# A change to a kernel

A Trainium2 kernel in Tile for eight cores. Each change is traced through the code before it is run; then its result is given, and at the end why.

## The inputs

From the reference program:

~~~python
D_MODEL = 2048
BATCH = 1
SEQ = 512
DEPTH = 1
HEAD_DIM = 128
N_Q_HEADS = 8
N_KV_HEADS = 2
Q_GROUP = N_Q_HEADS // N_KV_HEADS
ATTN_W = N_Q_HEADS * HEAD_DIM
KV_W = N_KV_HEADS * HEAD_DIM
Q_BLOCK = 128
ROPE_AXIS_DIM = HEAD_DIM // 2
ROPE_THETA = 10000.0
GRID_W = 64
CONV_W = D_MODEL // 2
CONV_K = 3
OFF_Q = 0
OFF_K = OFF_Q + ATTN_W
OFF_V = OFF_K + KV_W
OFF_CH = OFF_V + KV_W
OFF_CB = OFF_CH + CONV_W
OFF_CC = OFF_CB + CONV_W
OFF_GA = OFF_CC + CONV_W
OFF_GC = OFF_GA + D_MODEL
W_IN = OFF_GC + D_MODEL
PEER_HEADS = 8
PEER_N_KEYS = 128
PEER_N_EXPERTS = PEER_N_KEYS * PEER_N_KEYS
PEER_DK = 256
PEER_HALF = PEER_DK // 2
PEER_TOPK = 16
PEER_CHUNK = 128
PLE_DIM = 256
EPS = 1e-6
kernel_name = 'hybrid_gqa_shortconv_peer_encoder_block'
_drawn_inputs = setup_float32
def setup_float32(seed: int = 0) -> dict:
    key = jax.random.key(0)
    ks = jax.random.split(key, 20)
    f32 = jnp.float32
    nrm = lambda k, shape, s: jax.random.normal(k, shape, f32) * s
    gain = lambda k, shape: 1.0 + 0.05 * jax.random.normal(k, shape, f32)
    return {
        'x': nrm(ks[0], (BATCH, SEQ, D_MODEL), 1.0),
        'p': nrm(ks[1], (DEPTH, BATCH, SEQ, PLE_DIM), 1.0),
        'g_mix': gain(ks[2], (DEPTH, D_MODEL)),
        'w_in': nrm(ks[3], (DEPTH, D_MODEL, W_IN), D_MODEL ** -0.5),
        'g_q': gain(ks[4], (DEPTH, HEAD_DIM)),
        'g_k': gain(ks[5], (DEPTH, HEAD_DIM)),
        'conv_w': nrm(ks[6], (DEPTH, CONV_K, CONV_W), CONV_K ** -0.5),
        'w_attn_out': nrm(ks[7], (DEPTH, ATTN_W, D_MODEL), ATTN_W ** -0.5),
        'w_conv_out': nrm(ks[8], (DEPTH, CONV_W, D_MODEL), CONV_W ** -0.5),
        'w_out': nrm(ks[9], (DEPTH, D_MODEL, D_MODEL), D_MODEL ** -0.5),
        'g_ffn': gain(ks[10], (DEPTH, D_MODEL)),
        'w_peer_q': nrm(ks[11], (DEPTH, D_MODEL, PEER_HEADS * PEER_DK), D_MODEL ** -0.5),
        'peer_sub_keys': nrm(ks[12], (DEPTH, PEER_HEADS, 2, PEER_N_KEYS, PEER_HALF), PEER_HALF ** -0.5),
        'peer_u': nrm(ks[13], (DEPTH, PEER_N_EXPERTS, D_MODEL), D_MODEL ** -0.5),
        'peer_v': nrm(ks[14], (DEPTH, PEER_N_EXPERTS, D_MODEL), PEER_HEADS ** -0.5),
        'g_ple': gain(ks[15], (DEPTH, D_MODEL)),
        'w_ple': nrm(ks[16], (DEPTH, PLE_DIM, D_MODEL), PLE_DIM ** -0.5),
        'w_ple_gate': nrm(ks[17], (DEPTH, D_MODEL, D_MODEL), D_MODEL ** -0.5),
    }
def setup_float32(seed=0):
    import zlib
    import numpy as np
    out = dict(_drawn_inputs(seed))
    spreads = {}
    factors = {'g_q': 8.0, 'g_k': 7.56, 'g_ple': 6.606}
    for name, (base, spread) in spreads.items():
        noise = np.random.default_rng([zlib.crc32(name.encode()), seed]).standard_normal(out[name].shape)
        drawn = base * np.exp(spread * noise) if base else spread * noise
        out[name] = __import__('jax').numpy.asarray(drawn.astype(out[name].dtype))
    for name, factor in factors.items():
        out[name] = (out[name] * factor).astype(out[name].dtype)
    return out
def setup_inputs():
    return {k: jnp.asarray(v).astype(jnp.bfloat16) for k, v in setup_float32(0).items()}
~~~

## The kernel

This version passes the check below. Parts that the changes do not touch are left out, as marked.

~~~python
import contextlib
import numpy as np
import concourse.bass as bass
from concourse import mybir
from concourse.libnrt import PhysicalAddress
from concourse.replica_groups import get_dma_mask_from_physical, logical_to_physical_core_id
BF = mybir.dt.bfloat16
FP16 = mybir.dt.float16
F32 = mybir.dt.float32
U32 = mybir.dt.uint32
ALU = mybir.AluOpType
ACTF = mybir.ActivationFunctionType
AX = ("core_a", "core_b", "hbm")
GROUPS = [list(range(8))]
K = 1024
EPS = 1e-6
SEQ, D = 512, 2048
OFF_K, OFF_V, OFF_CH, OFF_CB, OFF_CC, OFF_GA, OFF_GC = 1024, 1280, 1536, 2560, 3584, 4608, 6656
def input_shard_spec():
    return {
        "p": (None, None, AX, None),
        "conv_w": (None, None, AX),
        "w_attn_out": (None, None, AX),
        "w_conv_out": (None, None, AX),
        "w_out": (None, AX, None),
        "w_peer_q": (None, None, AX),
        "peer_sub_keys": (None, AX, None, None, None),
        "peer_u": (None, AX, None),
        "peer_v": (None, AX, None),
    }
def _tables():
    inv = 10000.0 ** (-np.arange(0, 64, 2, dtype=np.float32) / 64.0)
    p = np.arange(128)
    row = np.stack([2 * i + p // 64 for i in range(4)], 1).astype(np.float32)
    ang = np.concatenate(
        [(row[:, :, None] * inv[None, None, :]).reshape(128, 128), (p % 64).astype(np.float32)[:, None] * inv[None, :]], 1
    )
    return np.concatenate([np.cos(ang), np.sin(ang)], axis=1).astype(np.float32)
def kernel(tc, ins, outs):
    nc = tc.nc
    out = outs[0]
    eye = np.concatenate([np.eye(128), np.tile(np.arange(128), (128, 1))], axis=1).astype(np.float16)
    eye_d = nc.inline_tensor(eye, name="eye")
    tab_d = nc.inline_tensor(_tables(), name="tables")
    tk = _tables().reshape(128, 2, 160)
# ... lines 46 to 59 left out
    own = nc.sync.snap(pid * 128)
    own2 = nc.sync.snap(pid * 256)
    tok = nc.sync.snap(pid * 64)
    st = contextlib.ExitStack()
    with st:
        st.enter_context(tc.manual_schedule(engines={mybir.EngineType.PE, mybir.EngineType.SP}))
        mem = st.enter_context(tc.tile_pool(name="mem", bufs=1))
        psp = st.enter_context(tc.tile_pool(name="psp", bufs=8, space=bass.MemoryType.PSUM))
        def T(name, shape, dt, off):
            return mem.tile(shape, dt, name=name, offset=int(off))
        nps = [0]
        def P(dt=F32):
            nps[0] += 1
            n = 512 if dt == F32 else 1024
            return psp.tile([128, n], dt, name=f"ps{nps[0]}", tag="bank")
        B0 = 192 * K
        c16 = T("c16", [128, 256], FP16, 98 * K)
        tabs = T("tabs", [128, 320], F32, 96 * K)
        identb = T("identb", [128, 128], BF, B0)
        halfb = T("halfb", [128, 128], BF, B0 + 512)
        iota = T("iota", [128, 128], FP16, B0 + 768)
        onesb = T("onesb", [128, 128], BF, B0 + 1024)
        identf2 = T("identf2", [128, 128], F32, B0 + 1536)
        gv = T("gv", [128, 64], F32, B0 + 2048)
        keysT = T("keysT", [128, 2, 128], F32, B0 + 2304)
        xoT = T("xoT", [128, 16, 64], BF, B0 + 3328)
        x1 = T("x1", [128, 16, 64], F32, B0 + 5376)
        small = B0 + 9472
        epst = T("epst", [128, 1], F32, small + 800)
        nc.gpsimd.memset(epst[:], EPS)
        mhalf = T("mhalf", [128, 1], F32, small + 768)
        nc.gpsimd.memset(mhalf[:], -0.5)
        def rsqrt(dst, src, shape):
            nc.gpsimd.tensor_tensor(out=dst, in0=src, in1=mhalf[:].to_broadcast(shape), op=ALU.pow)
        gr = T("gr", [64, 128], BF, small)
        nc.vector.memset(gr[:], 0.0)
        warm = T("warm", [128, 1], F32, small + 928)
        nc.scalar.activation(out=warm[:], in_=epst[:], func=ACTF.Sqrt)
        xts = []
        for i in range(4):
            t = T(f"x{i}", [128, D], BF, 40 * K + 4 * K * i)
            nc.sync.dma_start(out=t[:], in_=ins["x"][0, 128 * i : 128 * (i + 1), :])
            xts.append(t)
            if i == 0:
                nc.sync.dma_start(out=c16[:], in_=eye_d[:, :])
            if i == 1:
                for k, nm in enumerate(("g_mix", "g_ffn", "g_ple")):
                    nc.sync.dma_start(out=gr[16 * k : 16 * k + 16, :], in_=ins[nm][0].rearrange("(a b) -> a b", b=128))
                nc.sync.dma_start(out=gr[50:53, :], in_=ins["conv_w"][0])
        w_in = ins["w_in"][0].rearrange("(k p) n -> p k n", p=128)
        def load_w(name, off, cols, base):
            t = T(name, [128, 16, cols], BF, base)
            nc.sync.dma_start(out=t[:], in_=w_in[:, :, bass.ds(off, cols)])
            return t
        wga = load_w("wga", own2 + OFF_GA, 256, 24 * K)
        gqb = T("gqb", [128, 2, 128], BF, 101 * K)
        nc.sync.dma_start(out=gqb[:, 0, :], in_=ins["g_q"][0:1, :].to_broadcast([128, 128]))
        nc.sync.dma_start(out=gqb[:, 1, :], in_=ins["g_k"][0:1, :].to_broadcast([128, 128]))
        wkv = T("wkv", [128, 16, 256], BF, 0)
        for c, off in enumerate((kvo + OFF_K, kvo + OFF_V)):
            nc.sync.dma_start(out=wkv[:, :, 128 * c : 128 * (c + 1)], in_=w_in[:, :, bass.ds(off, 128)])
            if c == 0:
                tabk = T("tabk", [128, 128], F32, 109 * K)
                nc.sync.dma_start(out=tabk[:], in_=tabk_d[bass.ds(ktile, 1)].rearrange("a p f -> p (a f)"))
                nc.sync.dma_start(out=tabs[:], in_=tab_d[:, :])
        wq = load_w("wq", own, 128, 8 * K)
        wch = load_w("wch", own + OFF_CH, 128, 12 * K)
        wcc = load_w("wcc", own + OFF_CC, 128, 16 * K)
        wcb = load_w("wcb", own + OFF_CB, 128, 20 * K)
        nc.vector.memset(onesb[:], 1.0)
        identh = c16[:, 0:128]
        nc.gpsimd.tensor_copy(identb[:], identh)
        nc.gpsimd.tensor_copy(iota[:], c16[:, 128:256])
        gps = P(BF)
        nc.tensor.transpose(gps[:, 0:64], gr[:], identb[0:64, 0:64])
        identh2 = T("identh", [128, 128], FP16, B0 + 256)
        nc.gpsimd.tensor_copy(identh2[:], identh)
        nc.gpsimd.tensor_copy(identf2[:], identh)
        nc.gpsimd.tensor_scalar(out=halfb[:], in0=identh, scalar1=0.5, scalar2=None, op0=ALU.mult)
        gqk = T("gqk", [128, 2, 128], F32, 99 * K)
        gqs = T("gqs", [128, 2, 128], F32, 100 * K)
        nc.gpsimd.tensor_copy(gqk[:], gqb[:])
        gh = gqk[:].rearrange("p n (a h j) -> p (n a) h j", a=2, h=2)
        gsh = gqs[:].rearrange("p n (a h j) -> p (n a) h j", a=2, h=2)
        nc.gpsimd.tensor_scalar(out=gsh[:, :, 0, :], in0=gh[:, :, 1, :], scalar1=-1.0, scalar2=None, op0=ALU.mult)
        nc.gpsimd.tensor_copy(gsh[:, :, 1, :], gh[:, :, 0, :])
        ra = T("ra", [128, 4, 128], F32, 104 * K)
        rb = T("rb", [128, 4, 128], F32, 106 * K)
        rka = T("rka", [128, 1, 128], F32, 108 * K)
        rkb = T("rkb", [128, 1, 128], F32, 108 * K + 512)
        for dst, tb, g4, n, lo, nt in (
            (rka, tabk, gqk, 1, 0, 1), (rkb, tabk, gqs, 1, 64, 1), (ra, tabs, gqk, 0, 0, 4), (rb, tabs, gqs, 0, 160, 4),
        ):
            d5 = dst[:].rearrange("p i (a h j) -> p i a h j", a=2, h=2)
            g5 = g4[:, n, :].rearrange("p (a h j) -> p a h j", a=2, h=2)
            crow = tb[:, lo : lo + 32 * nt].rearrange("p (i j) -> p i j", j=32)
            ccol = tb[:, lo + 32 * nt : lo + 32 * nt + 32]
            for h in range(2):
                nc.gpsimd.tensor_tensor(
                    out=d5[:, :, 0, h, :], in0=crow, in1=g5[:, 0, h, :].unsqueeze(1).to_broadcast([128, nt, 32]),
                    op=ALU.mult,
                )
                nc.gpsimd.tensor_tensor(
                    out=d5[:, :, 1, h, :], in0=ccol.unsqueeze(1).to_broadcast([128, nt, 32]),
                    in1=g5[:, 1, h, :].unsqueeze(1).to_broadcast([128, nt, 32]), op=ALU.mult,
                )
        ssq = T("ssq", [128, 4, 2], F32, small + 256)
        rst = T("rst", [128, 4], F32, small + 288)
        hps = [P(FP16) for _ in range(8)]
        xns = [T(f"xn{i}", [128, D], FP16, 128 * K + 4 * K * i) for i in range(4)]
        def square(i):
            ca = 1152 if i == 3 else 1472
            nc.scalar.activation(out=xns[i][:, 0:ca], in_=xts[i][:, 0:ca], func=ACTF.Square, accum_out=ssq[:, i, 0:1])
            nc.vector.scalar_tensor_tensor(
                out=xns[i][:, ca:D], in0=xts[i][:, ca:D], scalar=1.0, in1=xts[i][:, ca:D], op0=ALU.mult, op1=ALU.mult,
                accum_out=ssq[:, i, 1:2],
            )
        def norm_stat(i):
            nc.vector.tensor_tensor(out=ssq[:, i, 0:1], in0=ssq[:, i, 0:1], in1=ssq[:, i, 1:2], op=ALU.add)
            nc.scalar.activation(
                out=ssq[:, i, 0:1], in_=ssq[:, i, 0:1], func=ACTF.Sqrt, scale=1.0 / D, bias=epst[:]
            )
        def norm_mult(i):
            nc.vector.reciprocal(rst[:, i : i + 1], ssq[:, i, 0:1])
            for cs in (slice(0, 1024), slice(1024, D)) if i == 3 else (slice(0, D),):
                nc.vector.tensor_scalar(
                    out=xns[i][:, cs], in0=xts[i][:, cs], scalar1=rst[:, i : i + 1], scalar2=None, op0=ALU.mult
                )
        def x_transposes(i):
            for dt in range(16):
                o = 256 * (dt % 4) + 128 * (i % 2)
                nc.tensor.transpose(
                    hps[4 * (i // 2) + dt // 4][:, o : o + 128], xns[i][:, 128 * dt : 128 * (dt + 1)], c16[:, 0:128]
                )
        hT = T("hT", [128, 16, 512], FP16, 144 * K)
        def h_evac(hf, on_act):
            for dt in range(16):
                o = 256 * (dt % 4)
                src = hps[4 * hf + dt // 4][:, o : o + 256]
                dst = hT[:, dt, 256 * hf : 256 * hf + 256]
                if dt in on_act:
                    nc.scalar.activation(out=dst, in_=src, func=ACTF.Copy, scale=gv[:, dt : dt + 1])
                else:
                    nc.vector.tensor_scalar(out=dst, in0=src, scalar1=gv[:, dt : dt + 1], scalar2=None, op0=ALU.mult)
        def zhalf(ps, w, c0, hf):
            for dt in range(16):
                nc.tensor.matmul(
                    ps[:, 256 * hf : 256 * hf + 256], lhsT=w[:, dt, c0 : c0 + 128],
                    rhs=hT[:, dt, 256 * hf : 256 * hf + 256], start=(hf == 0 and dt == 0), stop=(dt == 15),
                    skip_group_check=True,
                )
        square(0)
        norm_stat(0)
        square(1)
        norm_mult(0)
        x_transposes(0)
        nc.vector.tensor_copy(gv[:], gps[:, 0:64])
        norm_stat(1)
        square(2)
        norm_mult(1)
        x_transposes(1)
        norm_stat(2)
        square(3)
        norm_mult(2)
        h_evac(0, (1, 3, 5, 7, 9, 11, 13, 15))
        gap = [P(), P()]
        zhalf(gap[0], wga, 0, 0)
        x_transposes(2)
        norm_stat(3)
        norm_mult(3)
        x_transposes(3)
        zhalf(gap[1], wga, 128, 0)
        h_evac(1, (1, 3, 6, 8, 11, 13))
        zhalf(gap[0], wga, 0, 1)
        zhalf(gap[1], wga, 128, 1)
        identh = identh2
        def zcol(w, c0=0):
            ps = P()
            for dt in range(16):
                nc.tensor.matmul(
                    ps[:], lhsT=w[:, dt, c0 : c0 + 128], rhs=hT[:, dt, :], start=(dt == 0), stop=(dt == 15)
                )
            return ps
        def gate_tanh(nm, pss, off):
            res = []
            for ct, ps in enumerate(pss):
                sg = T(f"sg{nm}{ct}", [128, 512], F32, off + 2 * K * ct)
                nc.scalar.activation(out=sg[:], in_=ps[:], func=ACTF.Tanh, scale=0.5)
                res.append(sg)
            return res
        def evac(i, dst, src):
            if i % 2 == 0:
                nc.scalar.copy(dst, src)
            else:
                nc.vector.tensor_copy(dst, src)
        u_in = ins["peer_u"][0].rearrange("(i j) d -> i j d", j=128)
        UN = [40, 44, 24, 28]
        un, uT = [], []
        def load_un(e):
            t = T(f"un{e}", [128, D], BF, UN[e] * K)
            nc.sync.dma_start(out=t[:], in_=u_in[e])
            un.append(t)
        def transpose_un():
            e = len(uT)
            ut = T(f"uT{e}", [128, 16, 128], BF, 64 * K + 4 * K * e)
            for hh in range(2):
                ps = P(BF)
                for j in range(8):
                    dt = 8 * hh + j
                    nc.tensor.transpose(ps[:, 128 * j : 128 * (j + 1)], un[e][:, 128 * dt : 128 * (dt + 1)], identb[:])
                evac(0 if e else hh, ut[:, 8 * hh : 8 * hh + 8, :].rearrange("p a b -> p (a b)"), ps[:])
            uT.append(ut)
        qq = T("qq", [128, 4, 128], FP16, 116 * K)
        qkT = T("qkT", [128, 2, 512], FP16, 114 * K)
        qst = T("qst", [128, 5, 2], F32, small + 832)
        kvs = T("kvs", [128, 256], BF, 101 * K + 512)
        kva = T("kva", [128, 8, 256], BF, 160 * K)
        def norm_rope(ps, n, s0, sq, qn, t1, t2, a_tab, b_tab, dst):
            for k in range(n):
                nc.scalar.activation(
                    out=sq[:, k, :], in_=ps[:, 128 * k : 128 * k + 128], func=ACTF.Square,
                    accum_out=qst[:, s0 + k, 0:1],
                )
            nc.scalar.activation(
                out=qst[:, s0 : s0 + n, 0], in_=qst[:, s0 : s0 + n, 0], func=ACTF.Sqrt, scale=1.0 / 128.0, bias=epst[:]
            )
            nc.vector.reciprocal(qst[:, s0 : s0 + n, 1], qst[:, s0 : s0 + n, 0])
            for k in range(n):
                nc.vector.tensor_scalar(
                    out=qn[:, k, :], in0=ps[:, 128 * k : 128 * k + 128], scalar1=qst[:, s0 + k, 1:2], scalar2=None,
                    op0=ALU.mult,
                )
            nc.gpsimd.tensor_tensor(out=t1[:], in0=qn[:], in1=a_tab, op=ALU.mult)
            qnh = qn[:].rearrange("p n (a h j) -> p (n a) h j", a=2, h=2)
            t2h = t2[:].rearrange("p n (a h j) -> p (n a) h j", a=2, h=2)
            rbh = b_tab.rearrange("p n (a h j) -> p (n a) h j", a=2, h=2)
            for h in range(2):
                nc.vector.tensor_tensor(
                    out=t2h[:, :, h, :], in0=qnh[:, :, 1 - h, :], in1=rbh[:, :, h, :], op=ALU.mult
                )
            nc.vector.tensor_tensor(out=dst, in0=t1[:], in1=t2[:], op=ALU.add)
        kvp = P()
        for dt in range(16):
            nc.tensor.matmul(
                kvp[:, 0:256], lhsT=hT[:, dt, bass.ds(ptok, 128)], rhs=wkv[:, dt, :], start=(dt == 0), stop=(dt == 15)
            )
        nc.scalar.copy(kvs[:, 128:256], kvp[:, 128:256])
        norm_rope(
            kvp, 1, 4, T("ksq", [128, 1, 128], F32, 119 * K), T("kn", [128, 1, 128], F32, 119 * K + 512),
            T("kt1", [128, 1, 128], F32, 117 * K), T("kt2", [128, 1, 128], F32, 117 * K + 512), rka[:], rkb[:],
            kvs[:, 0:128].bitcast(FP16).unsqueeze(1),
        )
        with tc.collective(replica_groups=GROUPS, shared_outs=[kva[:]], sems=1) as cc:
            inc = cc.remote_dma_broadcast_einops(kva[:], kvs[:], remote_sem=cc.sems[0], repeat="R p f -> S p R f")
            cc.wait_inc(cc.sems[0], inc, acquire=[kva[:]])
        wgc = T("wgc", [128, 16, 256], BF, 32 * K)
        nc.gpsimd.tensor_copy(wgc[0:1, 0, 0:1], kvs[0:1, 0:1])
        nc.sync.dma_start(out=wgc[:], in_=w_in[:, :, bass.ds(own2 + OFF_GC, 256)])
        wao = T("wao", [128, 8, 256], BF, 56 * K)
        nc.sync.dma_start(out=wao[:], in_=ins["w_attn_out"][0].rearrange("(k p) n -> p k n", p=128))
        wco = T("wco", [128, 8, 256], BF, 60 * K)
        nc.sync.dma_start(out=wco[:], in_=ins["w_conv_out"][0].rearrange("(k p) n -> p k n", p=128))
        wo = T("wo", [128, 2, D], BF, 176 * K)
        nc.sync.dma_start(out=wo[:], in_=ins["w_out"][0].rearrange("(k p) n -> p k n", p=128))
        wpq = T("wpq", [128, 16, 256], BF, 184 * K)
        nc.sync.dma_start(out=wpq[:], in_=ins["w_peer_q"][0].rearrange("(k p) n -> p k n", p=128))
        keysn = T("keysn", [128, 2, 128], BF, 174 * K + 64)
        nc.sync.dma_start(out=keysn[:], in_=ins["peer_sub_keys"][0, 0].rearrange("a n c -> n a c"))
        xo = T("xo", [64, D], BF, 168 * K)
        nc.sync.dma_start(out=xo[:], in_=ins["x"][0, bass.ds(tok, 64), :])
        for hh in range(2):
            ps = P()
            for k in range(2):
                i = 2 * hh + k
                for dt in range(16):
                    nc.tensor.matmul(
                        ps[:, 128 * k : 128 * k + 128], lhsT=hT[:, dt, 128 * i : 128 * (i + 1)], rhs=wq[:, dt, :],
                        start=(k == 0 and dt == 0), stop=(dt == 15), skip_group_check=True,
                    )
            norm_rope(
                ps, 2, 2 * hh, T(f"sqk{hh}", [128, 2, 128], F32, 112 * K), T(f"qn{hh}", [128, 2, 128], F32, 113 * K),
                T(f"qt1{hh}", [128, 2, 128], F32, 118 * K), T(f"qt2{hh}", [128, 2, 128], F32, 102 * K),
                ra[:, 2 * hh : 2 * hh + 2, :], rb[:, 2 * hh : 2 * hh + 2, :], qq[:, 2 * hh : 2 * hh + 2, :],
            )
        sga = gate_tanh("a", gap, 120 * K)
        load_un(0)
        scale = float(128.0**-0.5)
        chs = T("chs", [128, 512], F32, 50 * K)
        cu = T("cu", [128, 520], F32, 172 * K)
        acc = T("acc", [128, 512], F32, 52 * K)
        cvT = T("cvT", [128, 512], BF, 49 * K)
        oT = T("oT", [128, 512], BF, 48 * K)
        nc.vector.memset(cu[:, 0:1], 0.0)
        nc.vector.memset(cu[:, 513:514], 0.0)
        pes = []
        def softmax(i):
            sp = P()
            nc.tensor.matmul(sp[:], lhsT=qkT[:, 0, 128 * i : 128 * (i + 1)], rhs=qkT[:, 1, :], start=True, stop=True)
            mx = T(f"mx{i}", [128, 4], F32, small + 320 + 32 * i)
            nc.vector.tensor_reduce(out=mx[:, 0:1], in_=sp[:], axis=mybir.AxisListType.X, op=ALU.max)
            nc.vector.tensor_scalar(out=mx[:, 1:2], in0=mx[:, 0:1], scalar1=-scale, scalar2=None, op0=ALU.mult)
            pe = T(f"pe{i}", [128, 512], FP16, 108 * K + K * i)
            nc.scalar.activation(
                out=pe[:], in_=sp[:], func=ACTF.Exp, bias=mx[:, 1:2], scale=scale, accum_out=mx[:, 2:3]
            )
            nc.vector.reciprocal(mx[:, 3:4], mx[:, 2:3])
            nc.vector.tensor_scalar(out=pe[:], in0=pe[:], scalar1=mx[:, 3:4], scalar2=None, op0=ALU.mult)
            pes.append(pe)
        def p_transpose(i):
            tp = P(FP16)
            for s in range(4):
                nc.tensor.transpose(tp[:, 128 * s : 128 * (s + 1)], pes[i][:, 128 * s : 128 * (s + 1)], identh[:])
            pT = T(f"pT{i}", [128, 4, 128], FP16, 104 * K + K * i)
            nc.vector.tensor_copy(pT[:].rearrange("p a b -> p (a b)"), tp[:, 0:512])
            return pT
        def o_part(i, pT):
            ops = P()
            for s in range(4):
                nc.tensor.matmul(ops[:, 0:128], lhsT=kva[:, bass.ds(pslot[s], 1), 128:256].rearrange("p a f -> p (a f)"), rhs=pT[:, s, :], start=(s == 0), stop=(s == 3))
            nc.scalar.copy(oT[:, 128 * i : 128 * (i + 1)], ops[:, 0:128])
        nc.scalar.copy(chs[:], zcol(wch)[:])
        for n in range(2):
            tp = P(FP16)
            for i in range(4):
                src = (
                    qq[:, i, :]
                    if n == 0
                    else kva[:, bass.ds(pslot[i], 1), 0:128].rearrange("p a f -> p (a f)").bitcast(FP16)
                )
                nc.tensor.transpose(tp[:, 128 * i : 128 * (i + 1)], src, identh[:])
            nc.vector.tensor_copy(qkT[:, n, :], tp[:, 0:512])
        ccp = P()
        for dt in range(16):
            if dt == 4:
                softmax(0)
            if dt == 8:
                softmax(1)
            nc.tensor.matmul(ccp[:], lhsT=wcc[:, dt, :], rhs=hT[:, dt, :], start=(dt == 0), stop=(dt == 15))
        softmax(2)
        softmax(3)
        nc.vector.tensor_tensor(out=cu[:, 1:513], in0=ccp[:], in1=chs[:], op=ALU.mult)
        nc.gpsimd.tensor_scalar(out=acc[:], in0=cu[:, 0:512], scalar1=gv[:, 50:51], scalar2=None, op0=ALU.mult)
        cbp = P()
        pts = []
        for dt in range(16):
            if dt in (2, 6, 10, 14):
                pts.append(p_transpose(dt // 4))
            nc.tensor.matmul(cbp[:], lhsT=wcb[:, dt, :], rhs=hT[:, dt, :], start=(dt == 0), stop=(dt == 15))
        for sc_ in (1, 2):
            nc.vector.scalar_tensor_tensor(
                out=acc[:], in0=cu[:, sc_ : sc_ + 512], scalar=gv[:, 50 + sc_ : 51 + sc_], in1=acc[:],
                op0=ALU.mult, op1=ALU.add,
            )
        for i in range(4):
            o_part(i, pts[i])
        nc.vector.tensor_tensor(out=cvT[:], in0=cbp[:], in1=acc[:], op=ALU.mult)
        cva = T("cva", [128, 8, 512], BF, 136 * K)
        oa = T("oa", [128, 8, 512], BF, 128 * K)
        with tc.collective(replica_groups=GROUPS, shared_outs=[cva[:], oa[:]], sems=2) as cc:
# ... lines 419 to 421 left out
            cc.wait_inc(cc.sems[1], inc, acquire=[oa[:]])
        sgc = gate_tanh("c", [zcol(wgc, 0), zcol(wgc, 128)], 124 * K)
        wpl = T("wpl", [128, 2, D], BF, 0)
        nc.gpsimd.tensor_copy(wpl[0:1, 0, 0:1], oT[0:1, 0:1])
        nc.sync.dma_start(out=wpl[:], in_=ins["w_ple"][0].rearrange("(k p) n -> p k n", p=128))
        po = T("po", [64, 256], BF, 8 * K)
        nc.sync.dma_start(out=po[:], in_=ins["p"][0, 0])
        NPE = 4
        for e in range(1, NPE):
# ... lines 431 to 439 left out
        ms, mt2 = [], []
        for ct in range(2):
            yc = P()
            for r in range(8):
                nc.tensor.matmul(
                    yc[:], lhsT=wco[:, r, 128 * ct : 128 * (ct + 1)], rhs=cva[:, r, :], start=(r == 0), stop=(r == 7)
                )
            t2 = T(f"mt2{ct}", [128, 512], F32, 112 * K + 2 * K * ct)
            nc.vector.scalar_tensor_tensor(
                out=t2[:], in0=sgc[ct][:], scalar=1.0, in1=yc[:], op0=ALU.add, op1=ALU.mult
            )
            mt2.append(t2)
        for ct in range(2):
            ya = P()
            for r in range(8):
                nc.tensor.matmul(
                    ya[:], lhsT=wao[:, r, 128 * ct : 128 * (ct + 1)], rhs=oa[:, r, :], start=(r == 0), stop=(r == 7)
                )
            t1 = T(f"mt1{ct}", [128, 512], F32, 108 * K + 2 * K * ct)
            nc.vector.scalar_tensor_tensor(
                out=t1[:], in0=sga[ct][:], scalar=1.0, in1=ya[:], op0=ALU.add, op1=ALU.mult
            )
            m = T(f"m{ct}", [128, 512], BF, 116 * K + K * ct)
            nc.vector.tensor_tensor(out=m[:], in0=t1[:], in1=mt2[ct][:], op=ALU.add)
            ms.append(m)
        transpose_un()
        WG = [(0, 4), (4, 4), (8, 4), (12, 2), (14, 2)]
        s2 = [T(f"s2_{g}", [128, 8, n, 64], BF, 144 * K + K * d0) for g, (d0, n) in enumerate(WG)]
        r2 = [T(f"r2_{g}", [128, 8, 64 * n], BF, 128 * K + K * d0) for g, (d0, n) in enumerate(WG)]
        x1g = T("x1g", [128, 16, 64], F32, 32 * K)
        sq1 = T("sq1", [128, 16, 64], BF, 36 * K)
        ple = T("ple", [128, 2, 512], F32, small + 2560)
        def ple_transposes():
            ptp = P(BF)
            for k in range(2):
                nc.tensor.transpose(ptp[:, 64 * k : 64 * (k + 1)], po[:, 128 * k : 128 * (k + 1)], identb[0:64, 0:64])
            pT2 = T("pT2", [128, 2, 64], BF, 8 * K + 512)
            nc.vector.tensor_copy(pT2[:].rearrange("p a b -> p (a b)"), ptp[:, 0:128])
            return pT2
        def ple_product(pT2, h):
            ps = P()
            for k in range(2):
                for q in range(4):
                    nc.tensor.matmul(
                        ps[32 * q : 32 * q + 32, :], lhsT=pT2[:, k, 32 * h : 32 * h + 32],
                        rhs=wpl[:, k, 512 * q : 512 * q + 512], start=(k == 0), stop=(k == 1), skip_group_check=True,
                    )
            nc.scalar.activation(out=ple[:, h, :], in_=ps[:], func=ACTF.Copy, scale=0.5)
        with tc.collective(replica_groups=GROUPS, shared_outs=[r[:] for r in r2], sems=len(WG)) as cc:
            for g, (d0, n) in enumerate(WG):
                for j in range(n):
                    dt = d0 + j
                    ps = P()
                    for ct in range(2):
                        nc.tensor.matmul(
                            ps[:], lhsT=wo[:, ct, 128 * dt : 128 * (dt + 1)], rhs=ms[ct][:], start=(ct == 0), stop=(ct == 1)
                        )
                    evac(j, s2[g][:, :, j, :], ps[:].rearrange("p (s t) -> p s t", t=64))
# ... lines 498 to 503 left out
            def x1_sum(g):
# ... lines 505 to 509 left out
                nc.tensor.matmul(
                    ps[:, 0:w], lhsT=identb[:], rhs=xoT[:, d0 : d0 + n, :].rearrange("p a t -> p (a t)"),
                    start=False, stop=True,
                )
                gs = slice(d0, d0 + n)
                nc.scalar.activation(out=sq1[:, gs, :].rearrange("p a t -> p (a t)"), in_=ps[:, 0:w], func=ACTF.Square)
                nc.vector.tensor_tensor(
                    out=x1g[:, gs, :], in0=ps[:, 0:w].rearrange("p (a t) -> p a t", t=64),
                    in1=gv[:, 16 + d0 : 16 + d0 + n].unsqueeze(2).to_broadcast([128, n, 64]), op=ALU.mult,
                )
                nc.vector.tensor_copy(x1[:, gs, :].rearrange("p a t -> p (a t)"), ps[:, 0:w])
            def x1_squares(g):
                d0, n = WG[g]
                for dt in range(d0, d0 + n):
                    nc.tensor.matmul(ssp[:, 0:64], lhsT=onesb[:], rhs=sq1[:, dt, :], start=(dt == 0), stop=(dt == 15))
            pT2 = ple_transposes()
            x1_sum(0)
            nc.scalar.activation(out=warm[:], in_=sq1[:, 0, 0:1], func=ACTF.Sqrt)
            x1_sum(1)
            ple_product(pT2, 0)
# ... lines 530 to 537 left out
            x1_squares(4)
        rs1 = T("rs1", [128, 64], F32, small + 512)
        nc.scalar.activation(out=rs1[:], in_=ssp[:, 0:64], func=ACTF.Sqrt, scale=1.0 / D, bias=epst[:])
        nc.vector.reciprocal(rs1[:], rs1[:])
        h2o = T("h2o", [128, 16, 64], FP16, 54 * K)
        for k in range(4):
            ks = slice(4 * k, 4 * k + 4)
            nc.vector.tensor_tensor(
                out=h2o[:, ks, :], in0=x1g[:, ks, :], in1=rs1[:].unsqueeze(1).to_broadcast([128, 4, 64]), op=ALU.mult
            )
        h2 = [T(f"h2_{k}", [128, 8, 256], FP16, 144 * K + 4 * K * k) for k in range(4)]
        with tc.collective(replica_groups=GROUPS, shared_outs=[h[:] for h in h2], sems=4) as cc:
            for k in range(4):
# ... lines 551 to 557 left out
        def h2k(dt):
            return h2[dt // 4][:, :, 64 * (dt % 4) : 64 * (dt % 4) + 64]
        for e in range(NPE, 16):
            ut = T(f"uT{e}", [128, 16, 128], BF, 64 * K + 4 * K * e)
            nc.sync.dma_start_transpose(out=ut[:], in_=u_in[e])
            uT.append(ut)
        pqs = T("pqs", [128, 2, 512], F32, 172 * K)
        pqp = [P(), P()]
# ... lines 566 to 574 left out
        def u_tile():
            e = len(hid)
            hd = T(f"hid{e}", [128, 512], BF, 176 * K + K * e)
            ps = P()
            for dt in range(16):
                nc.tensor.matmul(ps[:], lhsT=uT[e][:, dt, :], rhs=h2k(dt), start=(dt == 0), stop=(dt == 15))
            nc.scalar.activation(out=hd[:], in_=ps[:], func=ACTF.Gelu)
            hid.append(hd)
        u_tile()
        sc = T("sc", [128, 4, 2, 128], F32, 160 * K)
        sc2 = T("sc2", [128, 4, 2, 128], F32, 164 * K)
        for i in range(4):
            ps = P()
            for a in range(2):
                nc.tensor.matmul(
                    ps[:, 128 * a : 128 * (a + 1)], lhsT=pqs[:, a, 128 * i : 128 * (i + 1)], rhs=keysT[:, a, :],
                    start=(a == 0), stop=True, skip_group_check=True,
                )
            nc.scalar.copy(sc[:, i, :, :].rearrange("p a b -> p (a b)"), ps[:, 0:256])
        for e in range(1, 4):
            u_tile()
        iota8 = T("iota8", [128, 128, 8], FP16, 76 * K)
        nc.gpsimd.tensor_copy(iota8[:], iota[:].unsqueeze(2).to_broadcast([128, 128, 8]))
        for e in range(4, 7):
            u_tile()
        NEG = -3.0e38
# ... lines 601 to 615 left out
        for i in range(4):
            nc.vector.tensor_tensor(
                out=cand[:, i, :].rearrange("p (a b) -> p a b", b=16),
                in0=sv[:, i, 0, :].unsqueeze(2).to_broadcast([128, 16, 16]),
                in1=sv[:, i, 1, :].unsqueeze(1).to_broadcast([128, 16, 16]), op=ALU.add,
            )
            nc.vector.max(tv[:, i, 0:8], cand[:, i, :])
# ... lines 623 to 625 left out
            nc.vector.max_index(tp[:, i, 8:16], tv[:, i, 8:16], cand2[:, i, :])
        pk = T("pk", [128, 4, 3, 16], FP16, 170 * K)
        tau = T("tau", [128, 2, 4, 16], U32, 170 * K + 512)
        taf = T("taf", [128, 2, 4, 16], F32, 171 * K)
        nc.vector.tensor_scalar(out=tau[:, 0], in0=tp[:], scalar1=4, scalar2=None, op0=ALU.logical_shift_right)
        nc.vector.tensor_scalar(out=tau[:, 1], in0=tp[:], scalar1=15, scalar2=None, op0=ALU.bitwise_and)
        nc.vector.tensor_copy(taf[:].rearrange("p a b c -> p (a b c)"), tau[:].rearrange("p a b c -> p (a b c)"))
        eq = T("eq", [128, 4, 16, 16], F32, 136 * K)
        for a in range(2):
# ... lines 635 to 639 left out
            nc.vector.tensor_tensor(
                out=eq[:], in0=eq[:], in1=sif[:, :, a, :].unsqueeze(2).to_broadcast([128, 4, 16, 16]), op=ALU.mult
            )
            with nc.allow_low_precision("integers below 128 are exact in fp16"):
                nc.vector.tensor_reduce(out=pk[:, :, a, :], in_=eq[:], axis=mybir.AxisListType.X, op=ALU.add)
        ex = T("ex", [128, 4, 16], F32, 171 * K + 512)
        es = T("es", [128, 8], F32, 171 * K + 768)
        nc.vector.tensor_tensor(
            out=ex[:], in0=tv[:], in1=tv[:, :, 0:1].to_broadcast([128, 4, 16]), op=ALU.subtract
        )
        nc.scalar.activation(out=ex[:], in_=ex[:], func=ACTF.Exp)
        nc.vector.tensor_reduce(out=es[:, 0:4], in_=ex[:], axis=mybir.AxisListType.X, op=ALU.add)
        nc.vector.reciprocal(es[:, 4:8], es[:, 0:4])
        nc.vector.tensor_tensor(
            out=pk[:, :, 2, :], in0=ex[:], in1=es[:, 4:8].unsqueeze(2).to_broadcast([128, 4, 16]), op=ALU.mult
        )
        kp = P(FP16)
        for i in range(4):
            nc.tensor.transpose(
                kp[0:48, 128 * i : 128 * (i + 1)], pk[:, i].rearrange("p a b -> p (a b)"), identh[:]
            )
        pkT = T("pkT", [48, 512], FP16, small + 1024)
        nc.vector.tensor_copy(pkT[:], kp[0:48, 0:512])
        dpool = st.enter_context(tc.tile_pool(name="dpk", bufs=1, space=bass.MemoryType.DRAM))
        pkd = dpool.tile([3, 8, 16, 64], FP16, name="pkd")
        it = T("it", [128, 3, 64], FP16, small + 2048)
        mark = T("mark", [1, 16], FP16, small + 960)
        nc.vector.tensor_copy(mark[:], pk[0:1, 0, 0, :])
# ... lines 668 to 730 left out
        VG = [[(0, 4), (4, 4), (8, 4), (12, 4)], [(0, 4), (4, 4), (8, 4), (12, 2), (14, 2)]]
# ... lines 732 to 803 left out
        def gate_logits(h, g):
# ... lines 805 to 813 left out
            for dt in range(d0, d0 + n):
                for q in range(4):
# ... lines 816 to 819 left out
                    )
        def x2_transposes(h, xp, ks):
            for k in ks:
                nc.tensor.transpose(
                    xp[:, 128 * k : 128 * k + 128], x2[h][:, k].rearrange("p q t -> p (q t)"), identf2[:]
                )
            nc.scalar.copy(xnf[h][:, 128 * ks[0] : 128 * ks[-1] + 128], xp[:, 128 * ks[0] : 128 * ks[-1] + 128])
# ... lines 827 to 852 left out
        def store_half(h):
            w = 512 // NC7[h]
            with tc.If(pid == 0):
                for c in range(NC7[h]):
                    for q in range(4):
                        nc.sync.dma_start(
                            out=ov[h, q][:, :, w * c : w * c + w], in_=fa[h][c][32 * q : 32 * q + 32, :, :]
                        )
        def e6(h, gs):
            return tc.collective(replica_groups=GROUPS, shared_outs=[r6[h][g][:] for g in gs], sems=len(gs))
# ... lines 863 to 900 left out
~~~

## The check

Each version is built for the chip and then run in the instruction-level simulator with its race detector on. The run must end, and the outputs must be finite and agree with the reference within bounds. A version can fail by a data race, a semaphore race, a deadlock, NaN or inf, wrong values, a read of memory that it has not written, or a refusal by the build. The simulator fills memory that was never written with NaN and refuses most reads of bytes that still belong to an earlier tile. Tile gives a tile its slot at its first write; tiles of one tag take their slots in the order in which the code first writes them, while other ready work may be reordered; a deadlock over slots is found when the kernel is built.

## Change 1, to the kernel above

~~~diff
--- before.py
+++ after.py
@@ -95,23 +95,27 @@
         nc.vector.memset(gr[:], 0.0)
         warm = T("warm", [128, 1], F32, small + 928)
         nc.scalar.activation(out=warm[:], in_=epst[:], func=ACTF.Sqrt)
-        xts = []
-        for i in range(4):
-            t = T(f"x{i}", [128, D], BF, 40 * K + 4 * K * i)
-            nc.sync.dma_start(out=t[:], in_=ins["x"][0, 128 * i : 128 * (i + 1), :])
-            xts.append(t)
-            if i == 0:
-                nc.sync.dma_start(out=c16[:], in_=eye_d[:, :])
-            if i == 1:
-                for k, nm in enumerate(("g_mix", "g_ffn", "g_ple")):
-                    nc.sync.dma_start(out=gr[16 * k : 16 * k + 16, :], in_=ins[nm][0].rearrange("(a b) -> a b", b=128))
-                nc.sync.dma_start(out=gr[50:53, :], in_=ins["conv_w"][0])
+        nc.sync.dma_start(out=c16[:], in_=eye_d[:, :])
+        for k, nm in enumerate(("g_mix", "g_ffn", "g_ple")):
+            nc.sync.dma_start(out=gr[16 * k : 16 * k + 16, :], in_=ins[nm][0].rearrange("(a b) -> a b", b=128))
+        nc.sync.dma_start(out=gr[50:53, :], in_=ins["conv_w"][0])
+        xT = T("xT", [128, 16, 512], BF, 128 * K)
+        def load_xT(q):
+            nc.sync.dma_start_transpose(out=xT[:, 4 * q : 4 * q + 4, :], in_=ins["x"][0, :, 512 * q : 512 * q + 512])
         w_in = ins["w_in"][0].rearrange("(k p) n -> p k n", p=128)
         def load_w(name, off, cols, base):
             t = T(name, [128, 16, cols], BF, base)
             nc.sync.dma_start(out=t[:], in_=w_in[:, :, bass.ds(off, cols)])
             return t
-        wga = load_w("wga", own2 + OFF_GA, 256, 24 * K)
+        wga = T("wga", [128, 16, 256], BF, 24 * K)
+        def load_wga(hf):
+            ks = slice(8 * hf, 8 * hf + 8)
+            nc.sync.dma_start(out=wga[:, ks, :], in_=w_in[:, ks, bass.ds(own2 + OFF_GA, 256)])
+        load_xT(0)
+        load_wga(0)
+        for q in range(1, 4):
+            load_xT(q)
+        load_wga(1)
         gqb = T("gqb", [128, 2, 128], BF, 101 * K)
         nc.sync.dma_start(out=gqb[:, 0, :], in_=ins["g_q"][0:1, :].to_broadcast([128, 128]))
         nc.sync.dma_start(out=gqb[:, 1, :], in_=ins["g_k"][0:1, :].to_broadcast([128, 128]))
@@ -163,75 +167,58 @@
                     out=d5[:, :, 1, h, :], in0=ccol.unsqueeze(1).to_broadcast([128, nt, 32]),
                     in1=g5[:, 1, h, :].unsqueeze(1).to_broadcast([128, nt, 32]), op=ALU.mult,
                 )
-        ssq = T("ssq", [128, 4, 2], F32, small + 256)
-        rst = T("rst", [128, 4], F32, small + 288)
-        hps = [P(FP16) for _ in range(8)]
-        xns = [T(f"xn{i}", [128, D], FP16, 128 * K + 4 * K * i) for i in range(4)]
-        def square(i):
-            ca = 1152 if i == 3 else 1472
-            nc.scalar.activation(out=xns[i][:, 0:ca], in_=xts[i][:, 0:ca], func=ACTF.Square, accum_out=ssq[:, i, 0:1])
-            nc.vector.scalar_tensor_tensor(
-                out=xns[i][:, ca:D], in0=xts[i][:, ca:D], scalar=1.0, in1=xts[i][:, ca:D], op0=ALU.mult, op1=ALU.mult,
-                accum_out=ssq[:, i, 1:2],
-            )
-        def norm_stat(i):
-            nc.vector.tensor_tensor(out=ssq[:, i, 0:1], in0=ssq[:, i, 0:1], in1=ssq[:, i, 1:2], op=ALU.add)
-            nc.scalar.activation(
-                out=ssq[:, i, 0:1], in_=ssq[:, i, 0:1], func=ACTF.Sqrt, scale=1.0 / D, bias=epst[:]
-            )
-        def norm_mult(i):
-            nc.vector.reciprocal(rst[:, i : i + 1], ssq[:, i, 0:1])
-            for cs in (slice(0, 1024), slice(1024, D)) if i == 3 else (slice(0, D),):
+        sqx = T("sqx", [128, 16, 512], BF, 40 * K)
+        wgah = T("wgah", [128, 16, 256], FP16, 32 * K)
+        rx = T("rx", [128, 512], F32, 56 * K)
+        rx16 = T("rx16", [128, 512], FP16, 58 * K)
+        hT = T("hT", [128, 16, 512], FP16, 144 * K)
+        nc.vector.tensor_copy(gv[:], gps[:, 0:64])
+        ssx = P()
+        gap = [P(), P()]
+        def gate_weights(ks):
+            for dt in ks:
                 nc.vector.tensor_scalar(
-                    out=xns[i][:, cs], in0=xts[i][:, cs], scalar1=rst[:, i : i + 1], scalar2=None, op0=ALU.mult
-                )
-        def x_transposes(i):
-            for dt in range(16):
-                o = 256 * (dt % 4) + 128 * (i % 2)
-                nc.tensor.transpose(
-                    hps[4 * (i // 2) + dt // 4][:, o : o + 128], xns[i][:, 128 * dt : 128 * (dt + 1)], c16[:, 0:128]
-                )
-        hT = T("hT", [128, 16, 512], FP16, 144 * K)
-        def h_evac(hf, on_act):
-            for dt in range(16):
-                o = 256 * (dt % 4)
-                src = hps[4 * hf + dt // 4][:, o : o + 256]
-                dst = hT[:, dt, 256 * hf : 256 * hf + 256]
-                if dt in on_act:
-                    nc.scalar.activation(out=dst, in_=src, func=ACTF.Copy, scale=gv[:, dt : dt + 1])
-                else:
-                    nc.vector.tensor_scalar(out=dst, in0=src, scalar1=gv[:, dt : dt + 1], scalar2=None, op0=ALU.mult)
-        def zhalf(ps, w, c0, hf):
-            for dt in range(16):
-                nc.tensor.matmul(
-                    ps[:, 256 * hf : 256 * hf + 256], lhsT=w[:, dt, c0 : c0 + 128],
-                    rhs=hT[:, dt, 256 * hf : 256 * hf + 256], start=(hf == 0 and dt == 0), stop=(dt == 15),
-                    skip_group_check=True,
-                )
-        square(0)
-        norm_stat(0)
-        square(1)
-        norm_mult(0)
-        x_transposes(0)
-        nc.vector.tensor_copy(gv[:], gps[:, 0:64])
-        norm_stat(1)
-        square(2)
-        norm_mult(1)
-        x_transposes(1)
-        norm_stat(2)
-        square(3)
-        norm_mult(2)
-        h_evac(0, (1, 3, 5, 7, 9, 11, 13, 15))
-        gap = [P(), P()]
-        zhalf(gap[0], wga, 0, 0)
-        x_transposes(2)
-        norm_stat(3)
-        norm_mult(3)
-        x_transposes(3)
-        zhalf(gap[1], wga, 128, 0)
-        h_evac(1, (1, 3, 6, 8, 11, 13))
-        zhalf(gap[0], wga, 0, 1)
-        zhalf(gap[1], wga, 128, 1)
+                    out=wgah[:, dt, :], in0=wga[:, dt, :], scalar1=gv[:, dt : dt + 1], scalar2=None, op0=ALU.mult
+                )
+        def squares(q):
+            a, b = slice(4 * q, 4 * q + 2), slice(4 * q + 2, 4 * q + 4)
+            nc.scalar.activation(out=sqx[:, a, :], in_=xT[:, a, :], func=ACTF.Square)
+            nc.vector.tensor_tensor(out=sqx[:, b, :], in0=xT[:, b, :], in1=xT[:, b, :], op=ALU.mult)
+        def square_sums(q):
+            for dt in range(4 * q, 4 * q + 4):
+                nc.tensor.matmul(ssx[:], lhsT=onesb[:], rhs=sqx[:, dt, :], start=(dt == 0), stop=(dt == 15))
+        def gate_product(q):
+            for dt in range(4 * q, 4 * q + 4):
+                for ct in range(2):
+                    nc.tensor.matmul(
+                        gap[ct][:], lhsT=wgah[:, dt, 128 * ct : 128 * ct + 128], rhs=xT[:, dt, :],
+                        start=(dt == 0), stop=(dt == 15),
+                    )
+        squares(0)
+        square_sums(0)
+        gate_weights(range(0, 8))
+        gate_product(0)
+        squares(1)
+        gate_product(1)
+        square_sums(1)
+        squares(2)
+        square_sums(2)
+        squares(3)
+        square_sums(3)
+        nc.scalar.activation(out=rx[:], in_=ssx[:], func=ACTF.Sqrt, scale=1.0 / D, bias=epst[:])
+        nc.vector.reciprocal(rx[:], rx[:])
+        nc.vector.tensor_copy(rx16[:], rx[:])
+        gate_weights(range(8, 16))
+        gate_product(2)
+        gate_product(3)
+        for dt in range(16):
+            nc.vector.tensor_tensor(out=hT[:, dt, :], in0=xT[:, dt, :], in1=rx16[:], op=ALU.mult)
+            if dt % 2 == 0:
+                nc.vector.tensor_scalar(
+                    out=hT[:, dt, :], in0=hT[:, dt, :], scalar1=gv[:, dt : dt + 1], scalar2=None, op0=ALU.mult
+                )
+            else:
+                nc.scalar.activation(out=hT[:, dt, :], in_=hT[:, dt, :], func=ACTF.Copy, scale=gv[:, dt : dt + 1])
         identh = identh2
         def zcol(w, c0=0):
             ps = P()
@@ -341,7 +328,12 @@
                 T(f"qt1{hh}", [128, 2, 128], F32, 118 * K), T(f"qt2{hh}", [128, 2, 128], F32, 102 * K),
                 ra[:, 2 * hh : 2 * hh + 2, :], rb[:, 2 * hh : 2 * hh + 2, :], qq[:, 2 * hh : 2 * hh + 2, :],
             )
-        sga = gate_tanh("a", gap, 120 * K)
+        gas = []
+        for ct in range(2):
+            t = T(f"gas{ct}", [128, 512], F32, 120 * K + 2 * K * ct)
+            nc.vector.tensor_tensor(out=t[:], in0=gap[ct][:], in1=rx[:], op=ALU.mult)
+            gas.append(t)
+        sga = gate_tanh("a", gas, 120 * K)
         load_un(0)
         scale = float(128.0**-0.5)
         chs = T("chs", [128, 512], F32, 50 * K)
~~~

### Trace

1. The diff, hunk by hunk.
 - Hunk 1 removes the four `x{i}` loads at 40K to 56K. The `c16` and `gr` loads move first. It adds `xT` (BF, 16 KiB, 128K to 144K), filled by four `dma_start_transpose`, and splits the `wga` load into two halves of the dt index.
 - Hunk 2 removes `ssq`, `rst`, eight `hps` banks, `xns` and `zhalf`. It adds `sqx` (40K to 56K), `wgah` (32K to 40K), `rx` (56K to 58K), `rx16` (58K to 59K) and bank `ssx`; `gap[0]` and `gap[1]` become unnormalised products, and `hT` is formed from `xT`.
 - Hunk 3 adds `gas0` and `gas1`, F32, at `120 * K + 2 * K * ct`. It multiplies `gap` by `rx` into them and passes `gas` to `gate_tanh("a", gas, 120 * K)`.

2. Transposed loads. For q=0 the source `ins["x"][0, :, 0:512]` is 512 tokens by 512 features, and the destination `xT[:, 0:4, :]` is 128 by 4 by 512. Feature 128*j + p goes to partition p, block j. The kept `uT` load has the same form: `u_in[e]`, 128 by 2048, into `[128, 16, 128]`. The dtype is 2 bytes, the target is SBUF and the issuer is SP, all of which the Trainium skill's DMA page requires of a transpose. For q=3 the blocks are 12 to 15 and the features 1536 to 2047. All 16 blocks are filled.

3. `wga` halves. `ks = slice(0, 8)`, then `slice(8, 16)`. `gate_weights(range(0, 8))` reads the first half and `range(8, 16)` the second, so every `wgah[:, dt, :]` is written before `gate_product` reads that dt. `gate_product(0)` and `(1)` use dt 0 to 7; `(2)` and `(3)` come after the second `gate_weights`. No unwritten read.

4. `gv` and `onesb`. `nc.vector.tensor_copy(gv[:], gps[:, 0:64])` stands before the first `gate_weights`; `gps` comes from the `gr` transpose, whose `identb` is copied from `c16`. `onesb` is memset before `square_sums`. Both are closed by those earlier lines.

5. Accumulation. `square_sums` opens `ssx` at dt=0 and stops at dt=15, with `gate_product` between. Does a start in one group clear another's bits? `ssx`, `gap[0]` and `gap[1]` are three tiles of tag "bank", one bank each, and a start clears only its own bank. In `gate_product`, dt=0 starts each `gap[ct]` once, a middle trip (dt=7) adds, and dt=15 stops. Sound.

6. Bank count. The code writes `gps`, `ssx`, `gap0`, `gap1`, `kvp` and two query banks, seven live at most, and then `zcol(wch)` takes an eighth. `gps` ends at the `gv` copy, `ssx` at the Sqrt, and the `gap` banks at the `gas` multiplies, which need only `gap` and `rx`. No bank cycle appears here.

7. Arithmetic. `ssx` holds the sum of squares on all 128 partitions, since `onesb` is all ones; `rx` becomes 1/sqrt(sum/D + eps), one value per token column. The gate product is g times w times x, and `gap * rx` restores the norm. `hT` is `xT * rx16` and then times `gv`. Fp16 rounding of `rx16` is small. The values would match.

8. Operands. `gas` has one PSUM input, `gap`, and one SBUF input, `rx`, so VectorE takes at most one from PSUM. `wgah` FP16 against `xT` BF mixes two 2-byte dtypes; the old `zhalf` multiplied `wga` BF by `hT` FP16 in the passing kernel. Nothing illegal shows.

9. Reuse of `wgah` and `sqx` bytes. `wgc` at 32K to 40K has its first write in `nc.gpsimd.tensor_copy(wgc[0:1, 0, 0:1], kvs[0:1, 0:1])`, after all of `gate_product` in code. The last reader of `wgah` is `gate_product(3)`, ahead of `kvp` on PE. `un0` at 40K, `oT` at 48K, `chs` at 50K and `acc` at 52K come after `square_sums(3)`. These tiles simply wait for finished readers.

10. Reuse of `rx` bytes. `wao` is 8*256*2 = 4 KiB at 56K to 60K, so it covers `rx` and `rx16`. Its DMA stands in the code before `nc.vector.tensor_tensor(out=t[:], in0=gap[ct][:], in1=rx[:], op=ALU.mult)`. Is `rx` overwritten before that read? A tile's release depends on all of its accessors, the later `gas` reads included, so the `wao` DMA on SP must wait for both multiplies. They need `gap` (PE, before `kvp`) and `rx`, and no load that SP issues after `wao`. The query matmuls also need only earlier loads. If the release works that way, SP merely stalls; if it does not, `rx` would be read from foreign bytes. This place is at best tight.

11. Reuse of `gas` bytes. `gate_tanh` makes `sg = T(f"sg{nm}{ct}", [128, 512], F32, off + 2 * K * ct)`. With nm "a", off 120K and ct=0 that is `sga0` at 120K to 122K; `gas0` is at 120 * K + 0, also 120K to 122K. With ct=1 both stand at 122K to 124K. These are two separate tiles on the same bytes, not one tile used in place.

12. The activation traced. `nc.scalar.activation(out=sg[:], in_=ps[:], func=ACTF.Tanh, scale=0.5)` has `ps = gas[0]` and is the first write of `sga0`. To get its slot, `sga0` needs the bytes of `gas0` released. The release of `gas0` depends on all of its accessors: the multiply that writes it, and this same activation, its only reader. So the activation must wait for a release that can come only after the activation. For ct=1 the cycle is identical. Could another order break it? No: the cycle lies within one instruction. In the kernel above the source was a PSUM bank, so the shared 120K offset carried no such tie.

13. Weighing. The `gas`/`sga` cycle is independent of timing and is met while slots are assigned, before any simulated instruction. The `wao`/`rx` overlap is second and may only be a stall. Loads, groups, arithmetic and operands show no fault. The forecast is a slot deadlock found by the build at the Tanh; the remaining doubt is whether fixed-offset tiles follow the release rule for an element-for-element overwrite.

Verdict before the run: it deadlocks (chance of passing: 7 in 100).

### Result

The version deadlocked.

~~~text
concourse.bass_interp.DeadlockException: Deadlock detected!
Tile sga0_458 (needed by I-459, InstActivation from kernel.py::234) is waiting for a slot of tag 'offset=122880 bytes=2048 bufs=1 align_bytes=32' of pool 'mem' (bufs=1); all of that tag's slots are held by gas0_454.
Tile sga1_460 (needed by I-461, InstActivation from kernel.py::234) is waiting for a slot of tag 'offset=124928 bytes=2048 bufs=1 align_bytes=32' of pool 'mem' (bufs=1); all of that tag's slots are held by gas1_456.
If the tiles on a line above must be live at the same time, raise bufs= for their tag or give some of them another tag.
If tiles on the same bytes must be live at the same time, give one of them other bytes, for example with offset= or a larger ring window.
Core 0, ins I-739, InstTensorScalarPtr from kernel.py::451 deadlocked waiting for instruction I-459, InstActivation from kernel.py::234 to complete in instruction I-739
Core 0, ins I-741, InstTensorTensor from kernel.py::455 deadlocked waiting for instruction I-739, InstTensorScalarPtr from kernel.py::451 to complete in instruction I-741
Core 0, ins I-752, InstTensorScalarPtr from kernel.py::451 deadlocked waiting for instruction I-461, InstActivation from kernel.py::234 to complete in instruction I-752
Core 0, ins I-754, InstTensorTensor from kernel.py::455 deadlocked waiting for instruction I-752, InstTensorScalarPtr from kernel.py::451 to complete in instruction I-754
Core 0, ins I-792, InstMatmult from kernel.py::486 deadlocked waiting for instruction I-741, InstTensorTensor from kernel.py::455 to complete in instruction I-792
Core 0, ins I-793, InstMatmult from kernel.py::486 deadlocked waiting for instruction I-754, InstTensorTensor from kernel.py::455 to complete in instruction I-793
Core 0, ins I-793, InstMatmult from kernel.py::486 deadlocked waiting for instruction I-792, InstMatmult from kernel.py::486 to start in instruction I-793
[cut]
~~~

## Trying a fix

Step 12 found it: `sga0_458`, needed by I-459, waits at offset 122880 (120K) for `gas0_454`, which I-459 itself reads; `sga1_460` and I-461 repeat this at 124928. The printed waits start there; the message is cut. The Tanh must write the tile it reads.

~~~diff
--- before.py
+++ after.py
@@ -333,6 +333,7 @@
             t = T(f"gas{ct}", [128, 512], F32, 120 * K + 2 * K * ct)
             nc.vector.tensor_tensor(out=t[:], in0=gap[ct][:], in1=rx[:], op=ALU.mult)
+            nc.scalar.activation(out=t[:], in_=t[:], func=ACTF.Tanh, scale=0.5)
             gas.append(t)
-        sga = gate_tanh("a", gas, 120 * K)
+        sga = gas
         load_un(0)
         scale = float(128.0**-0.5)
~~~

In place, the Tanh asks for no new slot, and no bytes or banks are added; `sga` still holds two F32 tiles for the `mt1` products. `wao` must wait for both multiplies by `rx`, but they need no later SP load, and the message lists only the two `sga` tiles as waiting for slots. What remains is a fault in the transposed loads or in the values that the deadlock hid. Chance of passing: 85 in 100.

The patched version passed the check.

The run confirms the cure for the check: with the Tanh in place, the slot cycle is gone, and the transposed loads, the values and the `wao` reuse of the `rx` bytes pass as well, although the patched version was not run on a chip. The statement above that the Tanh must write the tile it reads is too strict: other free bytes for `gas` or `sga` would also remove the cycle, as the message itself suggests. No order is added and no part of the change is given up. No other printed place needs mending, since `gate_tanh("c", ...)` still reads PSUM banks.

## Why change 1 failed

A tile placed at a fixed offset gets its bytes at its first write, after the last use of every earlier tile on them. An instruction that reads the earlier tile while first writing the later one therefore waits on itself. The rule is how Tile orders overlapping tiles by offset. Before the change the Tanh read the PSUM tiles `gap`, so no tile that it read held those SBUF bytes.

On a chip. The build stops while the instructions are being ordered, so no program exists and nothing reaches a chip.

The trace in hindsight. The forecast of a slot deadlock was right and by the right cause: steps 11 and 12 decided it. Step 10 left the `wao` overlap with `rx` open. Tile makes the first write of `wao` wait for the last use of `rx`, and the patched version keeps that order and passes, so the overlap is only a wait.

To carry over. When a change gives an existing instruction a new source tile at a fixed offset, compare that offset with the offset of the tile the instruction writes first. Two tiles on the same bytes, one read by the other's first write, cannot be ordered; write in place, or give one of them other bytes.
